# A change to a kernel

A Trainium2 kernel in raw Bass. Each change is traced through the code before it is run; then its result is given, and at the end why.

## The inputs

From the reference program:

~~~python
D_MODEL = 1024
BATCH = 1
SEQ = 256
DEPTH = 2
CHUNK = 64
N_META = 16
BLOCK_Q = 128
MIX_WIDTH = D_MODEL
A_HEADS = 8
A_HEAD_DIM = (MIX_WIDTH // 2) // A_HEADS
A_WIDTH = A_HEADS * A_HEAD_DIM
B_GROUPS = 8
B_WIDTH = MIX_WIDTH // 2
B_CONV = 3
AB_IN = 3 * A_WIDTH + 3 * B_WIDTH
CF_INNER = D_MODEL
CF_CONV = 31
PEER_HEADS = 8
PEER_KEY_DIM = 256
PEER_HALF = PEER_KEY_DIM // 2
N_KEYS = 128
N_EXPERTS = N_KEYS * N_KEYS
PEER_TOPK = 16
PEER_BLOCK = 128
N_EVEN = (DEPTH + 1) // 2
N_ODD = DEPTH // 2
EPS = 1e-6
kernel_name = "hybrid_stickbreak_shortconv_conformer_peer"
_drawn_inputs = setup_inputs
def setup_inputs(seed: int = 0) -> dict:
    key = jax.random.key(seed)
    ks = jax.random.split(key, 20)
    n = lambda k, shape, s: jax.random.normal(k, shape, jnp.float32) * s
    D = D_MODEL
    return {
        "x": n(ks[0], (BATCH, SEQ, D), 1.0),
        "meta_tokens": n(ks[1], (N_META, D), 1.0),
        "mix_norm_g": 1.0 + n(ks[2], (DEPTH, D), 0.02),
        "ffn_norm_g": 1.0 + n(ks[3], (DEPTH, D), 0.02),
        "final_norm_g": 1.0 + n(ks[4], (D,), 0.02),
        "ab_w_in": n(ks[5], (N_EVEN, D, AB_IN), D ** -0.5),
        "ab_conv_w": n(ks[6], (N_EVEN, B_CONV, B_WIDTH), B_CONV ** -0.5),
        "ab_w_out": n(ks[7], (N_EVEN, MIX_WIDTH, D), MIX_WIDTH ** -0.5),
        "cf_w_pw1": n(ks[8], (N_ODD, D, 2 * CF_INNER), D ** -0.5),
        "cf_b_pw1": n(ks[9], (N_ODD, 2 * CF_INNER), 0.02),
        "cf_conv_w": n(ks[10], (N_ODD, CF_CONV, CF_INNER), CF_CONV ** -0.5),
        "cf_conv_b": n(ks[11], (N_ODD, CF_INNER), 0.02),
        "cf_ln_g": 1.0 + n(ks[12], (N_ODD, CF_INNER), 0.02),
        "cf_ln_b": n(ks[13], (N_ODD, CF_INNER), 0.02),
        "cf_w_pw2": n(ks[14], (N_ODD, CF_INNER, D), CF_INNER ** -0.5),
        "cf_b_pw2": n(ks[15], (N_ODD, D), 0.02),
        "peer_w_q": n(ks[16], (DEPTH, D, PEER_HEADS * PEER_KEY_DIM), D ** -0.5),
        "peer_sub_keys": n(ks[17], (DEPTH, 2, N_KEYS, PEER_HALF), PEER_HALF ** -0.5),
        "peer_u": n(ks[18], (DEPTH, N_EXPERTS, D), D ** -0.5),
        "peer_v": n(ks[19], (DEPTH, N_EXPERTS, D), PEER_HEADS ** -0.5),
    }
def setup_inputs(seed=0):
    import zlib
    import numpy as np
    out = dict(_drawn_inputs(seed))
    spreads = {}
    factors = {'final_norm_g': 2.882,
     'cf_b_pw1': 3.456,
     'cf_ln_g': 3.454,
     'cf_ln_b': 3.677,
     'cf_b_pw2': 2.72}
    for name, (base, spread) in spreads.items():
        noise = np.random.default_rng([zlib.crc32(name.encode()), seed]).standard_normal(out[name].shape)
        drawn = base * np.exp(spread * noise) if base else spread * noise
        out[name] = __import__('jax').numpy.asarray(drawn.astype(out[name].dtype))
    for name, factor in factors.items():
        out[name] = (out[name] * factor).astype(out[name].dtype)
    return out
~~~

## The kernel

This version passes the check below. Parts that the changes do not touch are left out, as marked.

~~~python
import concourse.bass as bass
from concourse import mybir
from contextlib import ExitStack
P = 128
D = 1024
C = D // P
META, SEQ = 16, 256
L = META + SEQ
AH, AW = 8, D // 2
DH, AC = AW // AH, AW // P
KC, CK = 3, 31
H, NK, NE = 8, 128, 16384
TOPK = 16
GT = P // H
NG = L // GT
EPS = 1e-6
LOW = -3.0e38
NB = 4
KEEP = 6
R = 12
NDIAG = 20
IN_ORDER = [0, 4, 1, 5, 2, 6, 3, 7, 8, 9, 10, 11, 16, 20, 17, 21, 18, 22, 19, 23, 12, 13, 14, 15]
TA = P
PAR = {}
NPAR = 0
for _name, _n in (("mix_g", 2 * C), ("ffn_g", 2 * C), ("fin_g", C), ("ab_w", KC * AC), ("pw1_b", 2 * C), ("cv_b", C),
# ... lines 27 to 33 stand in the diff
    TB = L - TA
    T2 = L - 2 * P
    ZW = 2 * TB + T2
    HH = AH // 2
    G0, G1 = NG, SEQ // GT
    N = G0 + G1
    GF = TA // GT
    GA = 9
    BLOCKS = [(0, GA * GT, META), (GA * GT, L - GA * GT, GA * GT)]
# ... lines 43 to 68 left out
    JOB = {}
    for name, count in (("inA", 24), ("outA", 8), ("qA", 16)):
# ... lines 71 to 76 left out
        for name, count in (("ss%d", 1), ("pw1%d", 16), ("conv%d", len(PECONV)), ("mean%d", 1), ("var%d", 1), ("pw2%d", 8),
                            ("ns%d", 1), ("q1%d", 16)):
# ... lines 79 to 84 left out
    for name, rows_, count in (("inB", [IN_ORDER.index(c) for c in IN_B], 24), ("outB", range(24, 32), 8), ("qB", range(32, 48), 16)):
# ... lines 86 to 92 left out
        for name, row, count in (("pw1%d", 48, 16), ("pw2%d", 64, 8), ("q1%d", 72, 16)):
# ... lines 94 to 106 left out
    with ctx:
        def sb(name, shape, dt=f32):
            return ctx.enter_context(nc.sbuf_tensor(name, shape, dt))
        def sem(name):
            return ctx.enter_context(nc.semaphore(name))
        ring = sb("ring", [P, R, 2 * D])
# ... lines 113 to 127 left out
        kept = sb("kept", [P, KEEP, C, P])
        hT = sb("hT", [P, C, L])
# ... lines 130 to 132 left out
        ident = sb("ident", [P, P])
# ... lines 134 to 137 left out
        sel = sb("sel", [P, GT])
        sel4 = sb("sel4", [P, GT])
        iota16 = sb("iota16", [P, TOPK])
        epsc = sb("epsc", [P, 1])
        rstd = sb("rstd", [P, L])
        yg = sb("yg", [P, C, H, GT])
        val = sb("val", [P, 2, TOPK])
        idx = sb("idx", [P, 2, TOPK], u32)
        idxf = sb("idxf", [P, 2, TOPK])
        rest = sb("rest", [P, 2, NK])
        pairs = sb("pairs", [P, 2, TOPK, TOPK])
        topv = sb("topv", [P, TOPK])
        topp = sb("topp", [P, TOPK], u32)
        posu = sb("posu", [P, 2, TOPK], u32)
        posf = sb("posf", [P, 2, TOPK])
        picked = sb("picked", [P, 2, TOPK])
        expert = sb("expert", [P, 2, TOPK], u32)
        negm = sb("negm", [P, 1])
        gexp = sb("gexp", [P, 2, TOPK])
        gsum = sb("gsum", [P, 2])
        grec = sb("grec", [P, 1])
        dots = sb("dots", [P, TOPK])
        gel = sb("gel", [P, TOPK])
        coef = sb("coef", [P, TOPK])
        mix = sb("mix", [P, TOPK, 2 * GT])
        osb = sb("osb", [P, D])
        BW = BLOCKS[0][1]
        side_ = sb("side", [P, 8448])
# ... lines 166 to 171 stand in the diff
        fo = sb("fo", [P, 2, C, GT])
        carve, room = carver(side_)
        sqb = carve(C, BW)
        diag = carve(NDIAG, P)
        gz = carve(C, L + CK - 1)
        ga = carve(4, BW)
# ... lines 178 to 198 left out
        carve, room = carver(flat[:, 0:8 * D])
# ... lines 200 to 202 left out
        A = carve(AH, TA)
        S = carve(AH, TA)
# ... lines 205 to 209 left out
        def weights_at(i):
# ... lines 211 to 213 left out
            if b >= NB + 16:
                return kept[:, b - NB - 16, :, :]
            return flat[:, (4 + b) * D:(5 + b) * D].rearrange("p (c n) -> p c n", n=P)
        ps = ctx.enter_context(nc.psum_tensor("ps", [P, 8, 512], f32))
        yrep = ps[:, 2:4, :].rearrange("p a b -> p (a b)")
        psc = ps[:, 4, 0:2 * NK]
# ... lines 220 to 225 stand in the diff
        convT = params[:, PAR["conv"]:PAR["conv"] + C * CK].rearrange("p (c k) -> p c k", k=CK)
        def tokens(n):
            return slice(place(n) * GT, place(n) * GT + GT)
        s_x = [sem("s_x0"), sem("s_x1"), sem("s_x2")]
        s_par = sem("s_par")
        s_w = [sem(f"s_w{b}") for b in range(NB + 16 + KEEP)]
# ... lines 232 to 262 left out
        s_proj = sem("s_proj")
# ... lines 264 to 288 left out
        s_g = [sem(f"s_g{i}") for i in range(R)]
        s_dot = sem("s_dot")
        s_gel = sem("s_gel")
        s_m = sem("s_m")
        s_vm = sem("s_vm")
        s_oe = sem("s_oe")
        s_ot = sem("s_ot")
# ... lines 296 to 298 left out
        s_dg = sem("s_dg")
        s_dgu = sem("s_dgu")
        s_cv = sem("s_cv")
        s_mu = sem("s_mu")
        s_xc = sem("s_xc")
        s_bsq = sem("s_bsq")
        s_rt = sem("s_rt")
# ... lines 306 to 311 stand in the diff
        s_fin = sem("s_fin")
        s_out = [sem("s_out0"), sem("s_out1")]
        Y_MIX = [3, 5]
        Y_FFN = [4, 6]
        def y_ready(n):
            return 1 + int(n >= GF) if n < G0 else Y_FFN[int(place(n) >= GA)]
        def evacuated(eng, name, k):
            m = JOB[name, k]
            eng.wait_ge(s_bank[m % 2], m // 2 + 1)
        block = ctx.enter_context(nc.Block())
        @block.sync
        def _(sp):
            for i in range(2):
                sp.dma_start(hT[:, i * C // 2:(i + 1) * C // 2, 0:TA],
                             xT[:, i * C // 2 * TA:(i + 1) * C // 2 * TA].rearrange("p (c t) -> p c t", t=TA)).then_inc(s_x[i], 16)
            for i, (row, job) in enumerate(STREAM):
# ... lines 328 to 335 stand in the diff
            nc.gpsimd.memset(epsc[:, :], EPS).then_inc(s_const, 1)
            nc.gpsimd.memset(ident[:, :], 0.0).then_inc(s_const, 1)
            nc.gpsimd.iota(iota16[:, :], [[1, TOPK]], base=0, channel_multiplier=0,
                           allow_small_or_imprecise_dtypes=True).then_inc(s_const, 1)
            pool.wait_ge(s_const, 4)
            nc.gpsimd.affine_select(out=ident[:, :], in_=ident[:, :], compare_op=ALU.not_equal, fill=1.0, base=0,
                                    pattern=[[-1, P]], channel_multiplier=1).then_inc(s_const, 1)
            nc.gpsimd.affine_select(out=tri[:, :], in_=ones[:, :], compare_op=ALU.is_ge, fill=0.0, base=0,
                                    pattern=[[-1, P]], channel_multiplier=1).then_inc(s_const, 1)
            nc.gpsimd.memset(cx[:, :, 0:KC - 1], 0.0).then_inc(s_pad, 1)
            nc.gpsimd.memset(mix[:, :, :], 0.0).then_inc(s_pad, 1)
            pool.wait_ge(s_half, 1)
            for n in range(N):
                for k in range(TOPK):
                    if k == 0 and n or k == 8 and n == 0:
                        pool.wait_ge(s_idx, n + 1)
                    i = n * TOPK + k
                    if i >= R:
                        pool.wait_ge(s_vm, i - R + 1)
                    elif i >= FREE:
                        pool.wait_ge(s_proj, JOB["inB", 2 * (i - FREE) + 1] + 1)
                    pool.indirect_dma_start(out=ring[:, i % R, :], out_offset=None, in_=uv,
                                            in_offset=bass.IndirectOffsetOnAxis(ap=expert[:, n % 2, k:k + 1], axis=0)
                                            ).then_inc(s_g[i % R], 16)
                if n == GF - 1:
                    pool.wait_ge(s_proj, JOB["qB", 15] + 1)
                    nc.gpsimd.memset(gz[:, :, 0:CK - 1], 0.0).then_inc(s_pad, 1)
        @block.scalar
        def _(act):
            act.dma_start(params[:, 0:PAR["conv"]], smalls[:, 0:PAR["conv"]]).then_inc(s_par, 16)
            for i in range(2):
                cs = slice(i * C // 2, (i + 1) * C // 2)
                act.wait_ge(s_x[i], 16)
                act.activation(sq[:, cs, :], hT[:, cs, 0:TA], ACT.Square).then_inc(s_sq, 1)
# ... lines 370 to 372 left out
            act.activation(rstd[:, 0:TA], ps[:, 7, 0:TA], ACT.Sqrt, bias=epsc[:, :], scale=1.0 / D).then_inc(s_rms, 1)
            act.dma_start(hT[:, :, TA:L], xT[:, C * TA:C * L].rearrange("p (c t) -> p c t", t=TB)).then_inc(s_x[2], 16)
            act.dma_start(params[:, PAR["conv"]:NPAR], smalls[:, PAR["conv"]:NPAR]).then_inc(s_par2, 16)
            act.wait_ge(s_x[2], 16)
            act.activation(sqB0[:, :, :], hT[:, :, TA:L], ACT.Square).then_inc(s_sqx, 1)
            for half in range(2):
                hs = slice(half * HH, (half + 1) * HH)
                z, a = Z[:, hs, :].rearrange("p h t -> p (h t)"), A[:, hs, :].rearrange("p h t -> p (h t)")
                act.wait_ge(s_z, 2 * half + 2)
                act.activation(Z[:, hs, :].rearrange("p (c i) t -> p c i t", i=2),
                               ps[:, 2:4, half * 2 * TA:(half + 1) * 2 * TA].rearrange("p i (c t) -> p c i t", t=TA), ACT.Copy,
                               scale=DH ** -0.5).then_inc(s_ze, 1)
                act.wait_ge(s_ze, half + 1)
                act.activation(a, z, ACT.Abs).then_inc(s_act, 1)
                act.wait_ge(s_act, 2 * half + 1)
                act.activation(a, a, ACT.Exp, scale=-1.0).then_inc(s_act, 1)
                act.wait_ge(s_act, 2 * half + 2)
                act.activation(a, a, ACT.Ln, bias=1.0).then_inc(s_ln, 1)
            act.wait_ge(s_vt, 1)
            act.copy(vtok[:, 0, :], ps[:, 4, :]).then_inc(s_vte, 1)
            for half in range(2):
                hs = slice(half * HH, (half + 1) * HH)
                act.wait_ge(s_lw, half + 1)
                act.activation(A[:, hs, :], Z[:, hs, :], ACT.Exp).then_inc(s_ew, 1)
            act.wait_ge(s_av, 1)
            act.copy(mixT[:, 0:AC, 0:TA], ps[:, 2, :].rearrange("p (c t) -> p c t", t=TA)).then_inc(s_ave, 1)
            act.wait_ge(s_ssx, 1)
            act.activation(rstd[:, TA:L], ps[:, 3, 0:TB], ACT.Sqrt, bias=epsc[:, :], scale=1.0 / D).then_inc(s_rmx, 1)
            for c in range(C):
                act.wait_ge(s_res, c + 1)
                act.activation(sq[:, c, :], hT[:, c, 0:TA], ACT.Square).then_inc(s_sq2, 1)
            act.wait_ge(s_ss, 2)
            act.activation(rstd[:, 0:TA], ps[:, 7, 0:TA], ACT.Sqrt, bias=epsc[:, :], scale=1.0 / D).then_inc(s_rms, 1)
            def rows(n):
# ... lines 407 to 409 left out
                act.copy(yg[:, :, :, :], yT[:, :, tokens(n)].unsqueeze(2).to_broadcast([P, C, H, GT])).then_inc(s_yg, 1)
# ... lines 411 to 414 left out
            def gates_(k):
                m = JOB["inB", k]
                src = ps[:, m % 2, 0:TB]
                act.wait_ge(s_proj, m + 1)
# ... lines 419 to 426 left out
                act.copy(dst, src).then_inc(s_bank[m % 2], 1)
            def scores_out(h):
                m = JOB["z", h]
                z = ZB[:, h % 4, :]
                act.wait_ge(s_proj, m + 1)
                if h == 0:
                    act.wait_ge(s_zp, 1)
                act.activation(z[:, 0:2 * TB], ps[:, m % 2, 0:2 * TB], ACT.Copy, scale=DH ** -0.5).then_inc(s_zeB, 1)
                act.activation(z[0:T2, 2 * TB:ZW], ps[0:T2, m % 2, 2 * TB:ZW], ACT.Copy, scale=DH ** -0.5).then_inc(s_zeB, 1)
                act.wait_ge(s_zeB, 2 * h + 2)
                act.sem_inc(s_bank[m % 2], 1)
                if h % 2:
# ... lines 439 to 441 left out
                    act.activation(a, a, ACT.Exp, scale=-1.0).then_inc(s_act, 1)
                    act.wait_ge(s_act, 5 + h)
                    act.activation(a, a, ACT.Ln, bias=1.0).then_inc(s_lnB, 1)
            def front(u):
                for name, k in FRONT.get(u, ()):
# ... lines 447 to 449 left out
                    if name == "vt":
                        n = P if k == 0 else T2
                        act.wait_ge(s_proj, m + 1)
                        act.copy(vtok[0:n, k + 1, :], ps[0:n, m % 2, :]).then_inc(s_bank[m % 2], 1)
                    if name == "z":
                        scores_out(k)
                    if name == "av":
                        act.wait_ge(s_proj, m + 1)
                        act.copy(mixT[:, k, :], ps[:, m % 2, 0:TB]).then_inc(s_bank[m % 2], 1)
                    if name == "ssB":
                        act.wait_ge(s_proj, m + 1)
# ... lines 461 to 464 left out
                    if name == "qB":
                        act.wait_ge(s_proj, m + 1)
# ... lines 467 to 475 left out
                if 15 <= u < 19:
                    act.wait_ge(s_resB, 2 * (u - 14))
                    cs = slice(2 * (u - 15), 2 * (u - 14))
                    act.activation(sqB[:, cs, :], hT[:, cs, TA:L], ACT.Square).then_inc(s_sqB, 1)
# ... lines 480 to 485 left out
            def side(n, q):
                w, v = window(n, q)
                c0, wi, o0 = BLOCKS[w]
                if v == 1:
                    act.wait_ge(s_ha, STEP0[w])
                    act.activation(sqb[:, :, 0:wi], hT[:, :, c0:c0 + wi], ACT.Square).then_inc(s_bsq, 1)
                if v == 2:
                    m = JOB["ss%d" % w, 0]
                    act.wait_ge(s_proj, m + 1)
                    act.activation(rs[:, 0:wi], ps[:, m % 2, 0:wi], ACT.Sqrt, bias=epsc[:, :], scale=1.0 / D).then_inc(s_rt, 1)
                    act.wait_ge(s_rt, 3 * w + 1)
                    act.sem_inc(s_bank[m % 2], 1)
                if 3 <= v < 7:
                    for c in (2 * v - 6, 2 * v - 5):
# ... lines 500 to 502 left out
                        act.wait_ge(s_proj, m + 1)
                        act.activation(ga[:, c % 4, 0:wi], ps[:, m % 2, 0:wi], ACT.Identity, bias=par("pw1_b", c)
                                       ).then_inc(s_bank[m % 2], 1)
                        act.wait_ge(s_proj, m + 2)
# ... lines 507 to 520 left out
                if 7 <= v < 15:
                    for i, c in enumerate(PECONV):
                        if 7 + ((i + 1) * CK - 1) // 20 == v:
                            m = JOB["conv%d" % w, i]
                            act.wait_ge(s_proj, m + 1)
                            if w:
                                act.wait_ge(s_rb, C)
# ... lines 528 to 531 left out
                if v == 15:
                    act.wait_ge(s_xc, w + 1)
                    act.activation(sqb[:, :, 0:P], cv[:, :, :], ACT.Square).then_inc(s_bsq, 1)
                if v == 16:
                    m = JOB["var%d" % w, 0]
                    act.wait_ge(s_proj, m + 1)
                    act.activation(rs[:, 0:P], ps[:, m % 2, 0:P], ACT.Sqrt, bias=epsc[:, :], scale=1.0 / D).then_inc(s_rt, 1)
# ... lines 539 to 545 left out
                if v == 20:
                    act.wait_ge(s_rb, C * (w + 1))
                    act.activation(sqb[:, :, 0:P], hT[:, :, o0:o0 + P], ACT.Square).then_inc(s_bsq, 1)
                    m = JOB["ns%d" % w, 0]
                    act.wait_ge(s_proj, m + 1)
                    act.activation(rs[:, 0:P], ps[:, m % 2, 0:P], ACT.Sqrt, bias=epsc[:, :], scale=1.0 / D).then_inc(s_rt, 1)
                    act.wait_ge(s_rt, 3 * w + 3)
                    act.sem_inc(s_bank[m % 2], 1)
                if 23 <= v < 27:
                    for k in range(4 * (v - 23), 4 * (v - 22)):
                        m = JOB["q1%d" % w, k]
                        act.wait_ge(s_proj, m + 1)
                        if k == 0:
                            act.wait_ge(s_sc, G0 + w * (GA - 1))
                        act.copy(qT[:, k % 2, 0:8, k // 2, :],
                                 ps[:, m % 2, 0:P].rearrange("p (g t) -> p g t", t=GT)).then_inc(s_bank[m % 2], 1)
            def final(n):
                act.wait_ge(s_ha, n + 1)
                act.activation(fsq[:, :, :], hT[:, :, tokens(n)], ACT.Square).then_inc(s_fsq, 1)
            def final_root(n):
                m = n - G0
                act.wait_ge(s_fs, m + 1)
                if m:
                    act.wait_ge(s_fin, m)
                act.activation(frs[:, :], pf, ACT.Sqrt, bias=epsc[:, :], scale=1.0 / D).then_inc(s_frt, 1)
            def evacuate(n):
                act.wait_ge(s_vm, TOPK * (n + 1))
                if n:
                    act.wait_ge(s_ot, n)
                act.copy(osb[:, :], po.rearrange("p a b -> p (a b)")).then_inc(s_oe, 1)
            def put(n):
                m = n - G0
                act.wait_ge(s_fin, m + 1)
                act.dma_start(out[m], fo[:, m % 2, :, :].rearrange("p c t -> p (c t)")).then_inc(s_out[m % 2], 16)
            for n in range(N):
                if n + 1 < N:
                    rows(n + 1)
# ... lines 583 to 588 stand in the diff
                    side(n, q)
                    if q == 1 and n > G0:
                        final(n - 1)
                if n > G0:
                    final_root(n - 1)
                if n > G0 + 1:
# ... lines 595 to 605 stand in the diff
                m = JOB[name, k]
                i = LOADED[m]
                pe.wait_ge(s_w[BUFFER[i]], 16 * (len(BEFORE[i]) + 1))
                if m >= 2:
                    pe.wait_ge(s_bank[m % 2], m // 2)
                for c in range(C):
                    last = pe.matmul(ps[:, m % 2, 0:w], weights_at(i)[:, c, :], rhs(c), start=(c == 0), stop=(c == C - 1))
                last.then_inc(s_proj, 1)
            def sums(name, src, w):
                m = JOB[name, 0]
                pe.wait_ge(s_bank[m % 2], m // 2)
                for c in range(C):
                    last = pe.matmul(ps[:, m % 2, 0:w], ones[:, :], src[:, c, 0:w], start=(c == 0), stop=(c == C - 1))
                last.then_inc(s_proj, 1)
# ... lines 620 to 622 left out
            for k in range(24):
# ... lines 624 to 629 left out
                if k in (5, 9):
                    half = k // 9
# ... lines 632 to 635 left out
                    for h in range(half * HH, (half + 1) * HH):
                        c, q0 = h // 2, DH * (h % 2)
                        mm = pe.matmul(ps[:, 2 + h % 2, c * TA:(c + 1) * TA], kT[q0:q0 + DH, c, 0:TA], qA[q0:q0 + DH, c, :],
                                       start=True, stop=True)
                        if h % HH >= 2:
                            mm.then_inc(s_z, 1)
                if k == 12:
                    evacuated(pe, "inA", 10)
                    evacuated(pe, "inA", 11)
                    for c in range(AC):
                        last = pe.transpose(ps[:, 4, c * P:(c + 1) * P], vA[:, c, :], ident[:, :])
                    last.then_inc(s_vt, 1)
                if k in (13, 16):
                    half = k // 16
                    pe.wait_ge(s_sp, half + 1)
                    pe.matmul(ps[:, 5 + half, :], tri[:, :], S[:, half * HH:(half + 1) * HH, :].rearrange("p h t -> p (h t)"),
                              start=True, stop=True).then_inc(s_suf, 1)
                if k == 21:
                    pe.wait_ge(s_vte, 1)
                    pe.wait_ge(s_ze, 2)
                    for h in range(AH):
# ... lines 657 to 659 left out
                        last = pe.matmul(ps[q0:q0 + DH, 2, c * TA:(c + 1) * TA], vtok[:, 0, h * DH:(h + 1) * DH], A[:, h, :],
                                         start=True, stop=True)
                    last.then_inc(s_av, 1)
# ... lines 663 to 684 left out
            def front(u):
                for name, k in FRONT.get(u, ()):
# ... lines 687 to 691 left out
                    if name == "vt":
# ... lines 693 to 697 left out
                        for c in range(AC):
                            last = pe.transpose(ps[0:n, m % 2, c * P:(c + 1) * P], vB[:, c, k * P:k * P + n], ident[:, :])
                        last.then_inc(s_proj, 1)
                    if name == "z":
# ... lines 702 to 708 left out
                        pe.matmul(ps[0:T2, m % 2, 2 * TB:ZW], kT[q0:q0 + DH, c, 2 * P:L], qB[q0:q0 + DH, c, P:TB],
                                  start=True, stop=True).then_inc(s_proj, 1)
                    if name == "suf":
# ... lines 712 to 719 left out
                        pe.matmul(ps[0:T2, b, 2 * TB:ZW], tri[0:T2, 0:T2], sv[0:T2, 2 * TB:ZW], start=True, stop=True
                                  ).then_inc(s_proj, 1)
                    if name == "av":
                        pe.wait_ge(s_bank[m % 2], m // 2)
                        pe.wait_ge(s_ewB, k + 1)
                        for i in range(2):
# ... lines 726 to 729 left out
                            last = pe.matmul(ps[q0:q0 + DH, m % 2, P:TB], vtok[0:T2, 2, hs], av[0:T2, 2 * TB:ZW], start=False,
                                             stop=True)
                        last.then_inc(s_proj, 1)
# ... lines 733 to 743 left out
            def scores(n):
# ... lines 745 to 752 left out
                for s in range(2) if n else (1,):
                    last = score(n, s)
                last.then_inc(s_sc, 1)
            def rows(n):
                pe.wait_ge(s_yg, n + 1)
                if n:
                    pe.wait_ge(s_dot, TOPK * n)
                for c in range(C):
                    last = pe.transpose(yrep[:, c * P:(c + 1) * P], yg[:, c, :, :].rearrange("p h t -> p (h t)"), ident[:, :])
                last.then_inc(s_yr, 1)
            def values(n, q):
                pe.wait_ge(s_m, 4 * n + q + 1)
                if q == 0 and n:
                    pe.wait_ge(s_oe, n)
                for half in range(2):
                    for j in range(4):
                        k = 4 * q + j
                        slot = (n * TOPK + k) % R
                        mm = pe.matmul(po[32 * j:32 * j + 32, half, :], mix[:, k, :],
                                       ring[:, slot, D + 512 * half:D + 512 * (half + 1)], start=(q == 0), stop=(q == 3))
                        if half == 1:
                            mm.then_inc(s_vm, 1)
            def back(n):
                pe.wait_ge(s_oe, n + 1)
                if n:
                    pe.wait_ge(s_ha, n)
                if n > G0:
                    pe.wait_ge(s_frt, n - G0)
# ... lines 781 to 786 stand in the diff
                last.then_inc(s_fs, 1)
            def side(n, q):
                w, v = window(n, q)
                c0, wi, o0 = BLOCKS[w]
                if v == 2:
                    pe.wait_ge(s_bsq, 3 * w + 1)
                    sums("ss%d" % w, sqb, wi)
# ... lines 794 to 797 left out
                if 7 <= v < 15:
                    pe.wait_ge(s_pad, 3)
                    pe.wait_ge(s_gz, C * (w + 1))
                    for i in range(20 * (v - 7), min(20 * (v - 6), len(TAPS))):
                        c, k = TAPS[i]
                        j = w * len(TAPS) + i
                        m = JOB["conv%d" % w, PECONV.index(c)]
# ... lines 805 to 807 left out
                        mm = pe.matmul(ps[:, m % 2, 0:P], diag[:, j % NDIAG, :], gz[:, c, o0 + k:o0 + k + P],
                                       start=(k == 0), stop=(k == CK - 1))
                        mm.then_inc(s_dgu, 1)
                        if k == CK - 1:
                            pe.wait_ge(s_dgu, j + 1)
                            pe.sem_inc(s_proj, 1)
# ... lines 814 to 839 left out
            for n in range(N):
                if n:
                    rows(n)
                if n:
                    values(n - 1, 3)
                    back(n - 1)
                for q in range(4):
                    front(4 * n + q)
                    side(n, q)
                    if q < 3:
                        values(n, q)
                    if q == 2 and n + 2 < N:
# ... lines 852 to 860 stand in the diff
            def link(ins):
                chain[0] += 1
                ins.then_inc(s_chain, 1)
                dve.wait_ge(s_chain, chain[0])
            dve.wait_ge(s_par, 16)
            for c in range(C):
                dve.wait_ge(s_x[c * 2 // C], 16)
                nc.vector.tensor_scalar(yT[:, c, 0:TA], hT[:, c, 0:TA], par("mix_g", c), None, ALU.mult).then_inc(s_hg, 1)
            dve.wait_ge(s_sq, 2)
            nc.vector.tensor_reduce(out=rs[:, 0:TA], in_=sq[:, :, :].rearrange("p c t -> p t c"), axis=AX, op=ALU.add
                                    ).then_inc(s_sum, 1)
            dve.wait_ge(s_const, 6)
            nc.vector.tensor_reduce(out=sel[:, :], in_=ident[:, :].rearrange("p (h t) -> p t h", t=GT), axis=AX,
                                    op=ALU.add).then_inc(s_sel, 1)
            nc.vector.tensor_reduce(out=sel4[:, :], in_=ident[:, :].rearrange("p (j t) -> p t j", t=2 * GT)[:, 0:GT, :],
                                    axis=AX, op=ALU.add).then_inc(s_sel, 1)
            nc.vector.tensor_scalar(above[:, :], tri[:, :], -1.0, 1.0, ALU.mult, ALU.add).then_inc(s_mask, 1)
            nc.vector.tensor_scalar(bar[:, :], tri[:, :], -1.0e4, None, ALU.mult).then_inc(s_mask, 1)
            dve.wait_ge(s_rms, 1)
            link(nc.vector.reciprocal(rstd[:, 0:TA], rstd[:, 0:TA]))
            dve.wait_ge(s_mask, 2)
            def four(t):
                return t.unsqueeze(1).to_broadcast([P, HH, TA])
            def softplus(half):
                s_ = S[:, half * HH:(half + 1) * HH, :]
                dve.wait_ge(s_ln, half + 1)
# ... lines 887 to 890 left out
                nc.vector.tensor_tensor(s_, s_, four(above[:, :]), ALU.mult).then_inc(s_sp, 1)
            def log_weights(half):
                z_ = Z[:, half * HH:(half + 1) * HH, :]
                dve.wait_ge(s_suf, half + 1)
# ... lines 895 to 902 left out
            def best_half(s, ready):
# ... lines 904 to 907 left out
                last = nc.vector.match_replace(rest[:, s, :], val[:, s, 0:8], sc[s], LOW)
                if s == 1:
                    last.then_inc(s_psc, 1)
                dve.drain()
                nc.vector.max(val[:, s, 8:16], rest[:, s, :])
            def route_first():
# ... lines 914 to 917 left out
                rows_of(0, slice(0, 8), spare).then_inc(s_half, 1)
# ... lines 919 to 924 left out
                rows_of(0, slice(8, 16), spare).then_inc(s_idx, 1)
            def route_best(n):
# ... lines 927 to 930 left out
                for s in range(2):
                    nc.vector.max_index(idx[:, s, 0:8], val[:, s, 0:8], sc[s])
                    last = nc.vector.match_replace(rest[:, s, :], val[:, s, 0:8], sc[s], LOW)
                last.then_inc(s_psc, 1)
# ... lines 935 to 956 left out
            def route_experts(n):
                dve.drain()
                nc.vector.max_index(topp[:, 8:16], topv[:, 8:16], c2)
                rows_of(n, slice(0, TOPK), hot).then_inc(s_idx, 1)
            def rows_of(n, ks, hot):
                count = ks.stop - ks.start
# ... lines 963 to 979 left out
            for k in range(24):
                m, row = JOB["inA", k], IN_ORDER[k]
                src = ps[:, m % 2, 0:TA]
                dve.wait_ge(s_proj, m + 1)
# ... lines 984 to 1029 left out
            for c in range(C):
                m = JOB["outA", c]
                dve.wait_ge(s_proj, m + 1)
# ... lines 1033 to 1036 left out
                nc.vector.tensor_scalar(hg2[:, c, :], hv, par("ffn_g", c), None, ALU.mult).then_inc(s_hg2, 1)
# ... lines 1038 to 1042 left out
                last = nc.vector.scalar_tensor_tensor(out=yT[:, c, TA:L], in0=hT[:, c, TA:L], scalar=par("mix_g", c),
                                                      in1=rstd[:, TA:L], op0=ALU.mult, op1=ALU.mult)
            last.then_inc(s_yx, 1)
            add_square(C - 1).then_inc(s_sum, 1)
            for c in range(AC):
                last = nc.vector.tensor_copy(cxB[:, c, 0:KC - 1], cx[:, c, TA:TA + KC - 1])
            dve.wait_ge(s_rms, 2)
            link(nc.vector.reciprocal(rstd[:, 0:TA], rstd[:, 0:TA]))
            for k in range(16):
                m = JOB["qA", k]
                dve.wait_ge(s_proj, m + 1)
# ... lines 1054 to 1059 left out
                if k == 3:
                    dve.wait_ge(s_hg2, C)
                    nc.vector.tensor_tensor(yT[:, :, 0:TA], hg2[:, :, :], rstd[:, 0:TA].unsqueeze(1).to_broadcast([P, C, TA]),
                                            ALU.mult).then_inc(s_y, 1)
            def front(u, i):
# ... lines 1065 to 1075 left out
                if u == 2:
                    nc.vector.tensor_tensor(mixT[:, AC + i, :], gate[:, i, :], ctB[:, i, :], ALU.mult).then_inc(s_bB, 1)
# ... lines 1078 to 1081 left out
                if u in (5, 7, 9, 11) and i < 3:
                    p = (u - 5) // 2
                    b = 2 * (p % 2)
                    if i < 2:
                        m = JOB["suf", 2 * p + i]
                        dve.wait_ge(s_proj, m + 1)
# ... lines 1088 to 1103 left out
                if u in (3, 5, 7, 9) and i == 3:
# ... lines 1105 to 1110 left out
                    nc.vector.tensor_tensor(s_[:, :, TB:TB + P], s_[:, :, TB:TB + P],
                                            above[:, :].unsqueeze(1).to_broadcast([P, 2, P]), ALU.mult)
                    link(nc.vector.tensor_tensor(s_[0:T2, :, 2 * TB:ZW], s_[0:T2, :, 2 * TB:ZW],
                                                 above[0:T2, 0:T2].unsqueeze(1).to_broadcast([T2, 2, T2]), ALU.mult))
                    dve.sem_inc(s_sB, 1)
                if 14 <= u < 18 and i < 2:
                    c = 2 * (u - 14) + i
                    m = JOB["outB", c]
                    dve.wait_ge(s_proj, m + 1)
                    hv = hT[:, c, TA:L]
# ... lines 1121 to 1123 left out
                if u == 19:
                    if i == 0:
                        dve.wait_ge(s_rmB, 1)
                        link(nc.vector.reciprocal(rstd[:, TA:L], rstd[:, TA:L]))
                    for c in (2 * i, 2 * i + 1):
                        last = nc.vector.scalar_tensor_tensor(out=yT[:, c, TA:L], in0=hT[:, c, TA:L], scalar=par("ffn_g", c),
                                                              in1=rstd[:, TA:L], op0=ALU.mult, op1=ALU.mult)
                    if i == 3:
                        last.then_inc(s_y, 1)
            def dot(n, k):
                i = n * TOPK + k
                dve.wait_ge(s_g[i % R], 16 * (i // R + 1))
# ... lines 1136 to 1155 stand in the diff
                nc.vector.tensor_tensor(hv, hv, pt, ALU.add).then_inc(s_ha, 1)
            def final_sum(n):
                dve.wait_ge(s_fsq, n - G0 + 1)
                nc.vector.tensor_reduce(out=fsum[:, :], in_=fsq[:, :, :].rearrange("p c t -> p t c"), axis=AX, op=ALU.add
                                        ).then_inc(s_fsum, 1)
            def finish(n):
                m = n - G0
                dve.wait_ge(s_frt, m + 1)
                link(nc.vector.reciprocal(frs[:, :], frs[:, :]))
                if m >= 2:
                    dve.wait_ge(s_out[m % 2], 16 * (m // 2))
                o = fo[:, m % 2, :, :]
                link(nc.vector.tensor_tensor(o, hT[:, :, tokens(n)], frs[:, :].unsqueeze(1).to_broadcast([P, C, GT]), ALU.mult))
                nc.vector.tensor_tensor(o, o, params[:, PAR["fin_g"]:PAR["fin_g"] + C].unsqueeze(2).to_broadcast([P, C, GT]),
                                        ALU.mult).then_inc(s_fin, 1)
            conv_at = [0]
            def taps(w, count):
                o0 = BLOCKS[w][2]
                for i in range(conv_at[0], min(conv_at[0] + count, CK * len(DVECONV))):
                    k, c = i // len(DVECONV), DVECONV[i % len(DVECONV)]
                    tap, src = convT[:, c, k:k + 1], gz[:, c, o0 + k:o0 + k + P]
                    if k == 0:
                        if w:
                            dve.wait_ge(s_rb, C)
                        ins = nc.vector.tensor_scalar(cv[:, c, :], src, tap, par("cv_b", c), ALU.mult, ALU.add)
# ... lines 1181 to 1187 left out
            def side(n, q, i):
                w, v = window(n, q)
                c0, wi, o0 = BLOCKS[w]
                if v == 2:
# ... lines 1192 to 1194 left out
                    for c in (2 * i, 2 * i + 1):
                        last = nc.vector.scalar_tensor_tensor(out=yT[:, c, c0:c0 + wi], in0=hT[:, c, c0:c0 + wi],
                                                              scalar=par("mix_g", C + c), in1=rs[:, 0:wi], op0=ALU.mult,
                                                              op1=ALU.mult)
                    if i == 3:
                        last.then_inc(s_y, 1)
                if 3 <= v < 7 and i in (1, 3):
# ... lines 1202 to 1205 left out
                    nc.vector.tensor_tensor(gz[:, c, CK - 1 + c0:CK - 1 + c0 + wi], ga[:, c % 4, 0:wi], sg[:, c % 4, 0:wi],
                                            ALU.mult).then_inc(s_gz, 1)
# ... lines 1208 to 1217 left out
                if v == 15 and i == 0:
                    m = JOB["mean%d" % w, 0]
                    dve.wait_ge(s_proj, m + 1)
# ... lines 1221 to 1225 left out
                if v == 16 and i == 0:
                    dve.wait_ge(s_rt, 3 * w + 2)
                    link(nc.vector.reciprocal(rs[:, 0:P], rs[:, 0:P]))
                    nc.vector.tensor_tensor(cv[:, :, :], cv[:, :, :], rs[:, 0:P].unsqueeze(1).to_broadcast([P, C, P]),
                                            ALU.mult).then_inc(s_xn, 1)
                if v in (17, 18):
                    c = 4 * (v - 17) + i
                    m = JOB["pw2%d" % w, c]
                    dve.wait_ge(s_proj, m + 1)
                    hv = hT[:, c, o0:o0 + P]
# ... lines 1236 to 1238 left out
                    dve.sem_inc(s_rb, 1)
                if v == 20:
                    if i == 0:
                        dve.wait_ge(s_rt, 3 * w + 3)
                        link(nc.vector.reciprocal(rs[:, 0:P], rs[:, 0:P]))
                    for c in (2 * i, 2 * i + 1):
                        last = nc.vector.scalar_tensor_tensor(out=yT[:, c, o0:o0 + P], in0=hT[:, c, o0:o0 + P],
                                                              scalar=par("ffn_g", C + c), in1=rs[:, 0:P], op0=ALU.mult,
                                                              op1=ALU.mult)
                    if i == 3:
                        last.then_inc(s_y, 1)
            best_half(1, s_sc)
            route_first()
            route_best(1)
            dve.wait_ge(s_pad, 2)
# ... lines 1254 to 1259 stand in the diff
                        if q:
                            side(n, q - 1, i)
                        elif n:
                            side(n - 1, 3, i)
                    if q == 0 and n + 1 < N:
                        route_pairs(n + 1)
                    if q == 1 and n + 1 < N:
                        route_experts(n + 1)
                    if q == 2 and n > G0 + 1:
                        finish(n - 2)
                    if q == 3 and n + 2 < N:
                        route_best(n + 2)
                    weights(n, q)
                    if q == 0 and n:
# ... lines 1274 to 1283 stand in the diff
    from concourse import mybir as _mybir
    from concourse.bass_utils import run_bass_kernel_spmd as _run
    a = {name: _np.asarray(v) for name, v in inputs.items()}
    def columns(v):
        return _np.asarray(v).reshape(-1, P).T
    def chunks(w, order):
        k, n = w.shape
        return w.reshape(k // P, P, n // P, P).transpose(2, 1, 0, 3).reshape(n // P, P, k)[order]
    x = _np.concatenate([a["meta_tokens"], a["x"][0]], axis=0)
    xT = x.T.reshape(C, P, L).transpose(1, 0, 2)
    xT = _np.concatenate([xT[:, :, :TA].reshape(P, -1), xT[:, :, TA:].reshape(P, -1)], axis=1)
    conv = a["cf_conv_w"][0].reshape(CK, C, P).transpose(2, 1, 0).reshape(P, C * CK)
    keys = a["peer_sub_keys"].transpose(3, 0, 1, 2).reshape(P, 4 * NK)
    smalls = _np.concatenate([columns(a["mix_norm_g"]), columns(a["ffn_norm_g"]), columns(a["final_norm_g"]),
                              columns(a["ab_conv_w"][0]), columns(a["cf_b_pw1"]), columns(a["cf_conv_b"]),
                              columns(a["cf_ln_g"]), columns(a["cf_ln_b"]), columns(a["cf_b_pw2"]), conv, keys], axis=1)
    pairs = [k for c in range(C) for k in (c, C + c)]
    halves = [2 * h + s for s in range(2) for h in range(H)]
    wall = _np.concatenate([chunks(a["ab_w_in"][0], IN_ORDER), chunks(a["ab_w_out"][0], range(8)),
# ... lines 1303 to 1316 stand in the diff
~~~

## The check

Each version is built for the chip and then run in the instruction-level simulator with its race detector on. The run must end, and the outputs must be finite and agree with the reference within bounds. A version can fail by a data race, a semaphore race, a deadlock, NaN or inf, wrong values, a read of memory that it has not written, or a refusal by the build. The simulator fills memory that was never written with NaN and refuses most reads of bytes that still belong to an earlier tile.

## Change 1, to the kernel above

~~~diff
--- before.py
+++ after.py
@@ -27,7 +27,7 @@
                   ("ln_g", C), ("ln_b", C), ("pw2_b", C), ("conv", C * CK), ("keys", 4 * NK)):
     PAR[_name] = NPAR
     NPAR += _n
-def hybrid_trunk(nc, xT, smalls, wall, uv, out):
+def hybrid_trunk(nc, xT, smalls, gains, wall, uv, out):
     f32, u32 = mybir.dt.float32, mybir.dt.uint32
     ALU, ACT = mybir.AluOpType, mybir.ActivationFunctionType
     AX = mybir.AxisListType.X
@@ -166,6 +166,10 @@
         xs = sb("xs", [P, BW])
         warm = sb("warm", [P, 1])
         rs = sb("rs", [P, BW])
+        ssq = sb("ssq", [GT, 2])
+        base = sb("base", [GT, 1])
+        root = sb("root", [GT, 1])
+        rinv = sb("rinv", [GT, 1])
         fsq = sb("fsq", [P, C, GT])
         fsum = sb("fsum", [P, GT])
         frs = sb("frs", [P, GT])
@@ -220,6 +224,9 @@
         po = ps[:, 5:7, :]
         pt = ps[:, 7, 0:C * GT].rearrange("p (c t) -> p c t", t=GT)
         pf = ps[:, 7, C * GT:C * GT + GT]
+        zr = ps[0:GT, 0:2, :]
+        grow, zg, junk = (kept[0:GT, i, :, :].rearrange("p c n -> p (c n)").rearrange("p (h d) -> p h d", h=2) for i in range(3))
+        out_rows = out[G1 - 1].rearrange("p f -> (p f)").rearrange("(t h d) -> t h d", h=2, d=D // 2)
         def par(name, i):
             return params[:, PAR[name] + i:PAR[name] + i + 1]
         keysT = params[:, PAR["keys"]:PAR["keys"] + 4 * NK].rearrange("p (s k) -> p s k", k=NK)
@@ -306,6 +313,15 @@
         s_xn = sem("s_xn")
         s_sz = sem("s_sz")
         s_rb = sem("s_rb")
+        s_grow = sem("s_grow")
+        s_vh = sem("s_vh")
+        s_oh = [sem("s_oh0"), sem("s_oh1")]
+        s_zr = sem("s_zr")
+        s_zs = sem("s_zs")
+        s_zg = sem("s_zg")
+        s_root = sem("s_root")
+        s_rinv = sem("s_rinv")
+        s_zf = [sem("s_zf0"), sem("s_zf1")]
         s_fsq = sem("s_fsq")
         s_fs = sem("s_fs")
         s_frt = sem("s_frt")
@@ -328,8 +344,14 @@
                 if BEFORE[i]:
                     sp.wait_ge(s_proj, STREAM[BEFORE[i][-1]][1] + 1)
                 sp.dma_start(weights_at(i).rearrange("p c n -> p (c n)"), wall[row]).then_inc(s_w[BUFFER[i]], 16)
-            for b in range(2):
-                sp.wait_ge(s_out[b], 16 * (G1 // 2))
+            sp.wait_ge(s_proj, JOB["pw11", 2] + 1)
+            sp.dma_start(kept[0:GT, 0, :, :].rearrange("p c n -> p (c n)"), gains[:, :]).then_inc(s_grow, 16)
+            sp.wait_ge(s_fin, G1 - 1)
+            sp.dma_start(out[G1 - 2], fo[:, (G1 - 2) % 2, :, :].rearrange("p c t -> p (c t)")).then_inc(s_out[(G1 - 2) % 2], 16)
+            sp.wait_ge(s_zf[0], 1)
+            sp.dma_start(out_rows[:, 0, :], zg[:, 0, :]).then_inc(s_out[(G1 - 1) % 2], 16)
+            sp.wait_ge(s_out[0], 16 * (G1 // 2))
+            sp.wait_ge(s_out[1], 16 * (G1 // 2 + 1))
         @block.gpsimd
         def _(pool):
             nc.gpsimd.memset(ones[:, :], 1.0).then_inc(s_const, 1)
@@ -583,6 +605,8 @@
                 if n:
                     evacuate(n - 1)
                 for q in range(4):
+                    if n == N - 1 and q == 3:
+                        break
                     act.wait_ge(s_dot, TOPK * n + 4 * q + 4)
                     act.activation(gel[:, 4 * q:4 * q + 4], dots[:, 4 * q:4 * q + 4], ACT.Gelu).then_inc(s_gel, 1)
                     front(4 * n + q)
@@ -595,11 +619,28 @@
                     put(n - 2)
                 if n + 1 < N:
                     gates(n + 1)
-            evacuate(N - 1)
-            put(N - 2)
-            final(N - 1)
-            final_root(N - 1)
-            put(N - 1)
+            act.activation(warm[:, :], epsc[:, :], ACT.Gelu)
+            for ks in (slice(12, 15), slice(15, 16)):
+                act.wait_ge(s_dot, TOPK * (N - 1) + ks.stop)
+                act.activation(gel[:, ks], dots[:, ks], ACT.Gelu).then_inc(s_gel, 1)
+            act.activation(warm[:, :], epsc[:, :], ACT.Sqrt)
+            act.wait_ge(s_ot, N - 1)
+            act.wait_ge(s_vh, 1)
+            act.copy(osb[:, 0:D // 2], po[:, 0, :]).then_inc(s_oh[0], 1)
+            act.wait_ge(s_proj, JOB["pw11", 2] + 1)
+            act.wait_ge(s_zr, 1)
+            act.activation(junk[:, 0, :], zr[:, 0, :], ACT.Square, accum_out=ssq[:, 0:1]).then_inc(s_zs, 1)
+            act.wait_ge(s_zs, 1)
+            act.activation(base[:, :], ssq[:, 0:1], ACT.Identity, bias=epsc[0:GT, :], scale=1.0 / D).then_inc(s_zs, 1)
+            act.wait_ge(s_zr, 2)
+            act.activation(junk[:, 1, :], zr[:, 1, :], ACT.Square, accum_out=ssq[:, 1:2]).then_inc(s_zs, 1)
+            act.wait_ge(s_zs, 3)
+            act.activation(root[:, :], ssq[:, 1:2], ACT.Sqrt, bias=base[:, :], scale=1.0 / D).then_inc(s_root, 1)
+            act.wait_ge(s_zg, 2)
+            act.wait_ge(s_rinv, 1)
+            act.activation(zg[:, 1, :], zg[:, 1, :], ACT.Copy, scale=rinv[:, :]).then_inc(s_zf[1], 1)
+            act.wait_ge(s_zf[1], 1)
+            act.dma_start(out_rows[:, 1, :], zg[:, 1, :]).then_inc(s_out[(G1 - 1) % 2], 16)
         @block.tensor
         def _(pe):
             def chunk(name, k, rhs, w):
@@ -781,6 +822,13 @@
                 for c in range(C):
                     last = pe.matmul(pt[:, c, :], osb[:, c * P:(c + 1) * P], sel4[:, :], start=True, stop=True)
                 last.then_inc(s_ot, 1)
+            def last_rows():
+                evacuated(pe, "q11", 14)
+                evacuated(pe, "q11", 15)
+                pe.wait_ge(s_rb, 2 * C)
+                for c in range(C):
+                    pe.matmul(zr[:, c // 4, c % 4 * P:(c % 4 + 1) * P], hT[:, c, tokens(N - 1)], ident[:, :],
+                              start=(c % 4 == 0), stop=False)
             def final_sums(n):
                 pe.wait_ge(s_fsum, n - G0 + 1)
                 last = pe.matmul(pf, ones[:, :], fsum[:, :], start=True, stop=True)
@@ -852,9 +900,20 @@
                         scores(n + 2)
                     if q == 2 and n > G0:
                         final_sums(n - 1)
-            values(N - 1, 3)
-            back(N - 1)
-            final_sums(N - 1)
+            last_rows()
+            for part, js in enumerate((range(3), range(3, 4))):
+                pe.wait_ge(s_m, 4 * N + part)
+                for half in range(2):
+                    for j in js:
+                        slot = (N * TOPK - 4 + j) % R
+                        mm = pe.matmul(po[32 * j:32 * j + 32, half, :], mix[:, TOPK - 4 + j, :],
+                                       ring[:, slot, D + 512 * half:D + 512 * (half + 1)], start=False, stop=True)
+                    if part == 1:
+                        mm.then_inc(s_vh, 1)
+            for half in range(2):
+                pe.wait_ge(s_oh[half], 1)
+                pe.matmul(zr[:, half, :], sel4[:, :], osb[:, half * D // 2:(half + 1) * D // 2], start=False, stop=True
+                          ).then_inc(s_zr, 1)
         @block.vector
         def _(dve):
             chain = [0]
@@ -1136,20 +1195,21 @@
                 row = ring[:, i % R, 0:D]
                 nc.vector.tensor_tensor_reduce(out=row, in0=row, in1=yrep, scale=1.0, scalar=0.0, op0=ALU.mult,
                                                op1=ALU.add, accum_out=dots[:, k:k + 1]).then_inc(s_dot, 1)
-            def weights(n, q):
-                ks = slice(4 * q, 4 * q + 4)
+            def weights(n, q, ks=None):
+                ks = ks or slice(4 * q, 4 * q + 4)
+                count = ks.stop - ks.start
                 if q == 0:
                     dve.wait_ge(s_exp, n + 1)
                     nc.vector.reciprocal(grec[:, :], gsum[:, n % 2:n % 2 + 1])
                     dve.drain()
-                dve.wait_ge(s_gel, 4 * n + q + 1)
+                dve.wait_ge(s_gel, 4 * n + q + 1 + int(ks == slice(15, 16)))
                 nc.vector.scalar_tensor_tensor(out=coef[:, ks], in0=gel[:, ks], scalar=grec[:, :],
                                                in1=gexp[:, n % 2, ks], op0=ALU.mult, op1=ALU.mult)
                 if n:
                     dve.wait_ge(s_vm, TOPK * (n - 1) + 4 * q + 4)
                 dve.drain()
-                nc.vector.tensor_tensor(mix[:, ks, 0:GT], coef[:, ks].unsqueeze(2).to_broadcast([P, 4, GT]),
-                                        sel[:, :].unsqueeze(1).to_broadcast([P, 4, GT]), ALU.mult).then_inc(s_m, 1)
+                nc.vector.tensor_tensor(mix[:, ks, 0:GT], coef[:, ks].unsqueeze(2).to_broadcast([P, count, GT]),
+                                        sel[:, :].unsqueeze(1).to_broadcast([P, count, GT]), ALU.mult).then_inc(s_m, 1)
             def add_back(n):
                 dve.wait_ge(s_ot, n + 1)
                 hv = hT[:, :, tokens(n)]
@@ -1254,6 +1314,8 @@
             for n in range(N):
                 dve.wait_ge(s_yr, n + 1)
                 for q in range(4):
+                    if n == N - 1 and q == 3:
+                        break
                     for i in range(4):
                         dot(n, 4 * q + i)
                         front(4 * n + q - 1, i)
@@ -1274,10 +1336,23 @@
                         add_back(n - 1)
                     if q == 2 and n > G0:
                         final_sum(n - 1)
+            for k in range(12, 15):
+                dot(N - 1, k)
+            weights(N - 1, 3, slice(12, 15))
             finish(N - 2)
-            add_back(N - 1)
-            final_sum(N - 1)
-            finish(N - 1)
+            dot(N - 1, 15)
+            weights(N - 1, 3, slice(15, 16))
+            dve.wait_ge(s_vh, 2)
+            nc.vector.tensor_copy(osb[:, D // 2:], po[:, 1, :]).then_inc(s_oh[1], 1)
+            dve.wait_ge(s_grow, 16)
+            for half in range(2):
+                dve.wait_ge(s_zr, half + 1)
+                nc.vector.tensor_tensor(zg[:, half, :], zr[:, half, :], grow[:, half, :], ALU.mult).then_inc(s_zg, 1)
+            dve.wait_ge(s_root, 1)
+            nc.vector.reciprocal(rinv[:, :], root[:, :]).then_inc(s_rinv, 1)
+            dve.wait_ge(s_zg, 2)
+            dve.wait_ge(s_rinv, 1)
+            nc.vector.tensor_scalar(zg[:, 0, :], zg[:, 0, :], rinv[:, :], None, ALU.mult).then_inc(s_zf[0], 1)
 def kernel(**inputs):
     import numpy as _np
     import concourse.bacc as _bacc
@@ -1303,14 +1378,17 @@
                             chunks(a["peer_w_q"][0], halves), chunks(a["cf_w_pw1"][0], pairs),
                             chunks(a["cf_w_pw2"][0], range(8)), chunks(a["peer_w_q"][1], range(16))], axis=0)
     uv = _np.concatenate([a["peer_u"].reshape(-1, D), a["peer_v"].reshape(-1, D)], axis=1)
+    gains = _np.tile(a["final_norm_g"].reshape(1, D), (GT, 1))
     nc = _bacc.Bacc("TRN2", target_bir_lowering=False, num_devices=1, dynamic_dma_scratch_size=4096)
     arrays, args = {}, []
-    for name, v in (("xT", xT), ("smalls", smalls), ("wall", wall), ("uv", uv)):
+    for name, v in (("xT", xT), ("smalls", smalls), ("gains", gains), ("wall", wall), ("uv", uv)):
         v = _np.ascontiguousarray(v)
         arrays[f"in_{name}_dram"] = v
         args.append(nc.dram_tensor(f"in_{name}_dram", v.shape, _mybir.dt.from_np(v.dtype), kind="ExternalInput").ap())
     args.append(nc.dram_tensor("out_0_dram", (SEQ // GT, P, C * GT), _mybir.dt.float32, kind="ExternalOutput").ap())
     hybrid_trunk(nc, *args)
     r = _run(nc, [arrays], core_ids=[0])
-    o = r.results[0]["out_0_dram"].reshape(SEQ // GT, P, C, GT)
-    return o.transpose(0, 3, 2, 1).reshape(1, SEQ, D)
+    o = r.results[0]["out_0_dram"]
+    last = o[-1].reshape(GT, D)
+    o = o.reshape(SEQ // GT, P, C, GT).transpose(0, 3, 2, 1).reshape(SEQ // GT, GT, D)
+    return _np.concatenate([o[:-1], last[None]], axis=0).reshape(1, SEQ, D)
~~~

### Trace

**Step 1. Hunks in order.**
- Signature: adds `gains`.
- SBUF: `ssq`, `base`, `root`, `rinv`, all on 16 partitions.
- Views: `zr` is PSUM banks 0 and 1, partitions 0-15; `grow`, `zg`, `junk` are `kept` tiles 0, 1, 2; `out_rows` views `out[15]`.
- Eleven semaphores.
- sync: loads `gains`, issues `out[14]` and half 0 of `out[15]`, has new final waits.
- scalar: breaks at n=32, q=3; new tail.
- tensor: `last_rows`, split values, two `sel4` matmuls replace `values`, `back`, `final_sums` of 32.
- vector: `weights` takes `ks`; break; new tail.
- Host: `gains` tiled to [16, 1024], last block read as rows.

**Step 2. Shapes.** N = 17 + 16 = 33. `out[15]` is [128, 128], 16384 elements, so `"(t h d) -> t h d"` with h=2, d=512 gives t=16. The host's `o[-1].reshape(GT, D)` matches. `gains` [16, 1024] matches the flattened `kept[0:16, 0]`. Shapes agree.

**Step 3. What do the breaks skip?** On the vector queue at n=32, q=3: four dots, `front(131, i)`, `side(32, 2, i)` and `weights(32, 3)`. The dots and weights return in the tail. PE still calls `front(131)` and `side(32, 3)`. Could a needed side step vanish? Scores for the last groups come from `scores(n + 2)`, at the latest n=30, and need q11's `qT`; so window 1 is over before n=32. `finish(30)` and `final_sum(31)` sit at q=2 and remain. On scalar, `final_root(31)` and `put(30)` follow the q loop and remain.

**Step 4. Counts.** `s_gel` is 131 after q=2 (4·32+3), then 132 and 133; `weights` waits for 132, then `+ int(ks == slice(15, 16))`, 133. Scalar waits `s_dot` 527 and 528, produced by `dot(32, 14)` and `dot(32, 15)`. `s_m` reaches 132 and 133; PE waits `4 * N + part`, the same. Gpsimd's last `s_vm` wait is 527-12+1 = 516, against 16·32+12 = 524 still given. `weights` waits `s_vm` 16·31+16 = 512. All are met.

**Step 5. Does the tail deadlock?** Vector's `finish(31)` waits `s_frt` 15, from scalar's `final_root(31)`, which waits `s_fs` 15 and `s_fin` 14. `s_fs` 15 is `final_sums(31)` at PE n=32, q=2, after `s_fsum` 15 from vector at q=2. `s_fin` 14 is `finish(30)`, also q=2. Vector's `finish(31)` also needs `s_out[0]` at 16·7 = 112; m=0,2,…,12 give seven. No cycle appears.

**Step 6. Output semaphores.** `s_out[0]`: eight DMAs, 128 = `16 * (G1 // 2)`. `s_out[1]`: m=1,…,13 are seven, plus two halves, 144 = `16 * (G1 // 2 + 1)`. Three of these may be in flight on `s_out[1]`; the Trainium skill's DMA page warns that a partial count can mix DMAs. The last partial wait is `finish(30)` at 96, before `put(30)` and both halves are issued; 144 is the full sum. `out[14]` on sync waits `s_fin` 15, after `finish(31)` fills `fo[:, 0]`.

**Step 7. Values split.** Slots are (524+j) % 12 = 8, 9, 10, 11. Part 0 issues j=0..2 for both banks, part 1 j=3, each with `start=False`; `values(32, 0)` started each quadrant, and j owns quadrant 32j. `s_vh` 1 comes after the last bank-5 matmul and 2 after the last bank-6 one. PE matmuls complete in program order, so scalar reads bank 5 while PE can only be in bank 6, and vector reads bank 6 afterwards.

**Step 8. `osb`.** Its last reader was `back(31)`. Scalar waits `s_ot` 32. Vector waited for 32 in `add_back(31)`. The two write different halves, and PE waits on `s_oh[half]`, each with a single producer.

**Step 9. `zr` accumulation.** Do eight small matmuls clear each other? `start=(c % 4 == 0)`: c=0 clears bank 0's bits in quadrant 0, and c=1..3 find clear bits and overwrite; bank 1 likewise from c=4. Then `sel4` with [16, 512] and `start=False` adds where all 512 column bits are set. The result is h plus the expert sum, rows being tokens. Earlier tenants of banks 0 and 1 are held by `evacuated(pe, "q11", 14)` and 15. The read of `hT[:, c, tokens(N - 1)]` is held by `s_rb` 16, and removing `add_back(32)` leaves no later writer.

**Step 10. `kept`.** Are tiles 0-2 dead when `gains` lands? Sync and scalar wait for `JOB["pw11", 2] + 1`. Which jobs use tiles 0-2 stands in left-out lines (BUFFER, LOADED); three tiles and index 2 are consistent with pw1 chunks 0-2 kept for the second window. `zg` and `junk` are written after `s_zr`, past every weight matmul on PE. Only `grow`, tile 0, depends on the unseen assignment.

**Step 11. Norm chain.** `s_zs`: 1 square of half 0, 2 `base`, 3 square of half 1. `base` waits for 1, `root` for 3, so both operands are complete. `root` = sqrt(ssq1/D + ssq0/D + eps). `rinv` follows `s_root`. The products wait `s_zg` 2 and `s_rinv` 1; `zg[:, 0]` is scaled on vector and `zg[:, 1]` on scalar, disjoint. Sync waits `s_zf[0]` and scalar waits `s_zf[1]` before their DMAs. `grow` is read after `s_grow` 16. The formula is right.

**Step 12. Operands.** `tensor_tensor` takes one PSUM input and one SBUF input, both at partition 0. `Copy` with a [16, 1] scale is a per-partition pointer operand, which ScalarE allows. Table loads for Gelu and Sqrt cost time only.

**Step 13. Do scalar and vector meet in one bank?** After `s_zr` 1, scalar squares `zr[:, 0, :]` while vector multiplies `zr[:, 0, :]` by `grow`; nothing orders the two. Both are in bank 0, quadrant 0. For bank 1 it is the same after `s_zr` 2. The Trainium skill's PSUM page says that simultaneous ScalarE and VectorE reads of one bank and quadrant raise a collision on silicon. Neither side writes, so no byte depends on the order, and the check is a simulator with a race detector. The printed passing code orders a PE write against a scalar read in bank 7 (`s_frt` in `back`), which shows care for write-against-read; it settles nothing for two reads. This stays an open hardware hazard, and a possible B.

**Step 14. Weighing.** Counts, values and waits close, and no write meets an unordered access in printed lines. The one exposure is the paired read of `zr`, met at the very end, if the check counts two reads as a conflict; second is the unseen `kept` assignment. The riskiest new access otherwise is `last_rows` into banks 0 and 1, closed by `evacuated(pe, "q11", 15)` and its companion. The forecast is a pass, with B as the leading alternative.

Verdict before the run: it passes the check (chance of passing: 68 in 100).

### Result

The version failed with a data race.

~~~text
PsumBankConflict: PSUM bank conflict (core 0): Activation READ(ps) and the earlier DVE READ(ps) both use PSUM bank 0, partitions 0-31, and nothing orders them: the earlier instruction is DVE instruction #2839 and engine Activation is only synchronized with DVE instructions through #2837.
Prior Instruction I-13627 : DVE TensorTensor wait:S[s_zr]>=1 out=[dt.float32@kept_set+1024:[[6144, 16], [1, 512]]] in=[dt.float32@ps_set:[[4096, 16], [1, 512]], dt.float32@kept_set:[[6144, 16], [1, 512]]] op=AluOpType.mult  update:S[s_zg]++1
Current Instruction I-4290 : ACT Activation wait:S[s_zr]>=1 out=[dt.float32@kept_set+2048:[[6144, 16], [1, 512]], dt.float32@ssq_set:[[2, 16], [1, 1]]] in=[dt.float32@ps_set:[[4096, 16], [1, 512]], 0, 1, 0] func=ActivationFunctionType.Square  update:S[s_zs]++1
~~~

## Trying a fix

Step 13 found it: I-4290, the ScalarE `Square`, and I-13627, the VectorE `mult`, both read bank 0, partitions 0-31, after only `s_zr`>=1; Activation has synchronized through #2837, not #2839. Each half's two reads need an order; VectorE can wait on the existing `s_zs`.

~~~diff
--- before.py
+++ after.py
@@ -1348,4 +1348,5 @@
             for half in range(2):
                 dve.wait_ge(s_zr, half + 1)
+                dve.wait_ge(s_zs, 2 * half + 1)
                 nc.vector.tensor_tensor(zg[:, half, :], zr[:, half, :], grow[:, half, :], ALU.mult).then_inc(s_zg, 1)
             dve.wait_ge(s_root, 1)
~~~

`s_zs` is 1 after the bank 0 square and 3 after the bank 1 square, so `2 * half + 1` orders both pairs. Neither square waits on `s_zg`, and `s_oh[1]` is raised before the loop, so no cycle forms. The increments to 2 and 3 follow the first in scalar order, and no count changes. The remaining risk is a hidden fault in the later root, scaling or output transfers, whose printed waits close. Chance of passing: 90 in 100.

The patched version passed the check.

The pass confirms that the one added wait closes the reported conflict and that no second fault was hidden behind it in the check; the patched version was not run on a chip. It cures the fault in both banks and gives up the overlap of the square with the product of the same half. The kept `s_zr` wait beside it is implied by `s_zs` and harmless.

## Why change 1 failed

The deciding rule is that two engines may not be in one PSUM bank and quadrant at once, reads included; it stands in the message and in the Trainium skill's PSUM page. Before the change the final square read `hT` in SBUF, so this pair of PSUM reads did not exist.

A run of the failing version on a chip would be exposed to harm: that page measured ScalarE-read against VectorE-read raising `PSUM_COLLISION`, mostly with wrong data. This kernel on a chip: not run.

The trace in hindsight. Step 13 found the exact pair and then talked it down: "Neither side writes, so no byte depends on the order". That is false by the PSUM page, which says colliding readers mostly get wrong data, and it names reads against reads. The step cited that page for the collision alone and dropped its data loss. It also treated "the check is a simulator with a race detector" as a reason for doubt, but the message shows that the check refuses two unordered reads of one bank and quadrant.

Step 14 repeated the error with "no write meets an unordered access", a test the rule does not use, and forecast a pass. The printed lines sufficed to foresee the failure.

Step 14's second exposure, the `kept` assignment, is unchanged in the patched version, which ran clean under the check. The recounted numbers of steps 4 to 7 and 11 hold. Step 3 has one wrong number: at n=32, q=3 the vector line `front(4 * n + q - 1, i)` gives `front(130, i)`, not `front(131, i)`; the patched version has the same breaks, so this did not decide the result.

To carry over. When a change lets two engines touch one PSUM bank and quadrant, at the same or at different columns, check that a chain of waits puts one access after the other has completed. Two reads by ScalarE and VectorE count as a conflict, and a wait that both share on the producing matmul does not order them against each other.
